# A change to a kernel

A Trainium2 kernel in raw Bass for eight cores. Each change is traced through the code before it is run; then its result is given, and at the end why.

## The reference

~~~python
import jax, jax.numpy as jnp
from jax import lax
import numpy as np
D_MODEL = 2048
BATCH = 2
SEQ = 4096
DEPTH = 1
CHUNK = 64
SGU_BLOCK = 128
D_SGU = D_MODEL // 2
SGU_HEADS = 8
SGU_HEAD_DIM = D_SGU // SGU_HEADS
D_POOL = D_MODEL // 2
POOL_WINDOWS = (2, 4, 8, 16)
POOL_GROUPS = len(POOL_WINDOWS)
POOL_GROUP_DIM = D_POOL // POOL_GROUPS
D_FF = -(-8 * D_MODEL // (3 * 256)) * 256
D_IN = 2 * D_SGU + D_POOL + 2 * D_MODEL
EPS = 1e-6
kernel_name = "hybrid_sgu_pool_gated_block"
def rms_norm(x, g):
    xf = x.astype(jnp.float32)
    y = xf * lax.rsqrt(jnp.mean(xf * xf, axis=-1, keepdims=True) + EPS)
    return (y * g.astype(jnp.float32)).astype(x.dtype)
def layer_norm(x, g, b):
    xf = x.astype(jnp.float32)
    mu = jnp.mean(xf, axis=-1, keepdims=True)
    xc = xf - mu
    y = xc * lax.rsqrt(jnp.mean(xc * xc, axis=-1, keepdims=True) + EPS)
    return (y * g.astype(jnp.float32) + b.astype(jnp.float32)).astype(x.dtype)
def sgu_mixer(u, v, ln_g, ln_b, w_s, b_s):
    bsz, s, _ = v.shape
    nb = s // SGU_BLOCK
    v = layer_norm(v, ln_g, ln_b)
    idx = jnp.arange(SGU_BLOCK)
    mask = (idx[:, None] // CHUNK) >= (idx[None, :] // CHUNK)
    w = jnp.where(mask[None], w_s, 0)
    vb = v.reshape(bsz, nb, SGU_BLOCK, SGU_HEADS, SGU_HEAD_DIM)
    mixed = jnp.einsum('hij,bnjhd->bnihd', w, vb) + b_s.T[None, None, :, :, None]
    return u * mixed.reshape(bsz, s, D_SGU)
def pool_mixer(p, w_pool, scale):
    bsz, s, _ = p.shape
    pf = p.astype(jnp.float32)
    c = jnp.cumsum(pf, axis=1)
    count = jnp.arange(1, s + 1, dtype=jnp.float32)
    means = []
    for gi, w in enumerate(POOL_WINDOWS):
        cg = c[..., gi * POOL_GROUP_DIM:(gi + 1) * POOL_GROUP_DIM]
        lag = jnp.pad(cg[:, :s - w], ((0, 0), (w, 0), (0, 0)))
        means.append((cg - lag) / jnp.minimum(count, w)[None, :, None])
    pooled = (jnp.concatenate(means, axis=-1) - pf).astype(p.dtype)
    pooled = pooled.reshape(bsz, s, POOL_GROUPS, POOL_GROUP_DIM)
    y = jnp.einsum('bsgc,gcd->bsgd', pooled, w_pool).reshape(bsz, s, D_POOL)
    return y * scale
def setup_inputs(seed: int = 0) -> dict:
    key = jax.random.key(seed)
    ks = jax.random.split(key, 20)
    f32 = jnp.float32
    def nrm(k, shape, fan_in):
        return jax.random.normal(k, shape, f32) * (fan_in ** -0.5)
    def gain(k, shape):
        return 1.0 + 0.02 * jax.random.normal(k, shape, f32)
    L = DEPTH
    return {
        "x": jax.random.normal(ks[0], (BATCH, SEQ, D_MODEL), f32),
        "norm1_pre": gain(ks[1], (L, D_MODEL)),
        "w_in": nrm(ks[2], (L, D_MODEL, D_IN), D_MODEL),
        "v_ln_g": gain(ks[3], (L, D_SGU)),
        "v_ln_b": 0.02 * jax.random.normal(ks[4], (L, D_SGU), f32),
        "sgu_w": nrm(ks[5], (L, SGU_HEADS, SGU_BLOCK, SGU_BLOCK), SGU_BLOCK),
        "sgu_b": gain(ks[6], (L, SGU_HEADS, SGU_BLOCK)),
        "pool_w": nrm(ks[7], (L, POOL_GROUPS, POOL_GROUP_DIM, POOL_GROUP_DIM), POOL_GROUP_DIM),
        "pool_scale": gain(ks[8], (L, D_POOL)),
        "w_a_out": nrm(ks[9], (L, D_SGU, D_MODEL), D_SGU),
        "w_b_out": nrm(ks[10], (L, D_POOL, D_MODEL), D_POOL),
        "w_mix_out": nrm(ks[11], (L, D_MODEL, D_MODEL), D_MODEL),
        "norm1_post": gain(ks[12], (L, D_MODEL)),
        "norm2_pre": gain(ks[13], (L, D_MODEL)),
        "w_ffn_gate": nrm(ks[14], (L, D_MODEL, D_FF), D_MODEL),
        "w_ffn_up": nrm(ks[15], (L, D_MODEL, D_FF), D_MODEL),
        "w_ffn_down": nrm(ks[16], (L, D_FF, D_MODEL), D_FF),
        "norm2_post": gain(ks[17], (L, D_MODEL)),
    }
def reference(x, norm1_pre, w_in, v_ln_g, v_ln_b, sgu_w, sgu_b, pool_w, pool_scale,
              w_a_out, w_b_out, w_mix_out, norm1_post, norm2_pre, w_ffn_gate,
              w_ffn_up, w_ffn_down, norm2_post):
    s1 = D_SGU
    s2 = 2 * D_SGU
    s3 = s2 + D_POOL
    s4 = s3 + D_MODEL
    for l in range(DEPTH):
        h = rms_norm(x, norm1_pre[l])
        z = jnp.einsum('bsd,de->bse', h, w_in[l])
        uv = jax.nn.gelu(z[..., :s2], approximate=False)
        u, v = uv[..., :s1], uv[..., s1:]
        p = z[..., s2:s3]
        gate_a = jax.nn.sigmoid(z[..., s3:s4])
        gate_b = jax.nn.sigmoid(z[..., s4:])
        y_a = sgu_mixer(u, v, v_ln_g[l], v_ln_b[l], sgu_w[l], sgu_b[l])
        y_b = pool_mixer(p, pool_w[l], pool_scale[l])
        merged = (gate_a * jnp.einsum('bsc,cd->bsd', y_a, w_a_out[l])
                  + gate_b * jnp.einsum('bsc,cd->bsd', y_b, w_b_out[l]))
        mix_out = jnp.einsum('bsd,de->bse', merged, w_mix_out[l])
        x = x + rms_norm(mix_out, norm1_post[l])
        h = rms_norm(x, norm2_pre[l])
        hid = (jax.nn.silu(jnp.einsum('bsd,df->bsf', h, w_ffn_gate[l]))
               * jnp.einsum('bsd,df->bsf', h, w_ffn_up[l]))
        ffn_out = jnp.einsum('bsf,fd->bsd', hid, w_ffn_down[l])
        x = x + rms_norm(ffn_out, norm2_post[l])
    return x
~~~

## The kernel

This version passes the check below. Parts that the changes do not touch are left out, as marked.

~~~python
import contextlib
import numpy as np
import ml_dtypes
import concourse.bass as bass
import concourse.mybir as mybir
from concourse.bass_utils import run_bass_kernel_spmd
F32 = mybir.dt.float32
BF16 = mybir.dt.bfloat16
U8 = mybir.dt.uint8
AF = mybir.ActivationFunctionType
ALU = mybir.AluOpType
ESZ = {F32: 4, BF16: 2, U8: 1}
D = 2048
DS = 1024
DFF = 5632
NFC = DFF // 128
EPS = 1e-6
NCORES = 8
TOK = 1024
HT = 512
HALO = 16
ARENA_BYTES = 212736
GRAN = 256
class Op:
    __slots__ = ("eng", "fn", "R", "W", "dma", "group", "deps", "signal", "sem", "sigval", "key", "after", "idx")
    def __init__(self, eng, fn, R, W, dma, group):
        self.eng, self.fn, self.R, self.W, self.dma, self.group = eng, fn, R, W, dma, group
        self.deps = []
        self.signal = False
        self.sem = None
        self.sigval = 0
        self.key = None
        self.after = []
        self.idx = -1
class Sched:
    def __init__(self, nc):
        self.nc = nc
        self.ops = []
# ... lines 39 to 54 left out
        for st, cnt in dims:
            span += (cnt - 1) * abs(st)
        lo = off * es
        hi = (off + span) * es
# ... lines 59 to 66 left out
        for st, cnt in outer:
# ... lines 68 to 79 left out
    def add(self, eng, fn, reads=(), writes=(), dma=False, group=None, after=()):
        R, W = [], []
        for x in reads:
            R.extend(self.res(x))
        for x in writes:
            W.extend(self.res(x))
        op = Op(eng, fn, R, W, dma, group)
        if dma:
            op.key = group if group is not None else ("k", eng) + tuple(W[0])
        op.after = list(after)
        op.idx = len(self.ops)
        self.ops.append(op)
        return op
# ... lines 93 to 134 left out
    def emit(self, sems_ctx):
# ... lines 136 to 152 left out
        for op in self.ops:
            if op.dma and op.group is not None:
                op.sigval = group_total[op.sem]
        semh = {}
# ... lines 157 to 160 left out
        for op in self.ops:
            per_eng.setdefault(op.eng, []).append(op)
        def run(engname, e):
            waited = {}
            for op in per_eng.get(engname, []):
                need = {}
                for d in op.deps:
                    dop = self.ops[d]
                    if need.get(dop.sem, 0) < dop.sigval:
                        need[dop.sem] = dop.sigval
                for s, v in need.items():
                    if waited.get(s, 0) < v:
                        e.wait_ge(semh[s], v)
                        waited[s] = v
                if op.fn is None:
                    continue
                ins = op.fn(e)
                if op.signal:
                    ins.then_inc(semh[op.sem], 16 if op.dma else 1)
        return run
K = 1024
def build_program():
    nc = bass.Bass("TRN2", target_bir_lowering=False)
    def din(name, shape, dt=F32):
        return nc.dram_tensor(name, list(shape), dt, kind="ExternalInput").ap()
    x_ext = din("x_ext", [TOK, D])
    w_v = din("w_v", [2, 128, 16, 512])
    w_u = din("w_u", [8, 128, 16, 128])
    xT = din("xT", [16, 128, HALO + TOK])
    w_pA = din("w_pA", [16, 128, 512])
    w_pB = din("w_pB", [4, 128, 16, 128])
    w_gab = din("w_gab", [16, 128, 48, 128])
    w_pool = din("w_pool", [128, 4, 2, 256])
    w_mix = din("w_mix", [4, 128, 16, 512])
    w_gu = din("w_gu", [NFC, 128, 32, 128])
    w_dn = din("w_dn", [4, 11, 128, 4, 512])
    sgwT_d = din("sgwT", [128, 8, 128])
    sgub_d = din("sgub", [128, 8, 128])
    gp1_d = din("gp1", [128, D])
    gp2_d = din("gp2", [128, D])
    g2_d = din("g2", [128, D])
    tab_d = din("tab", [128, 128])
    ident_d = din("ident", [128, 128], BF16)
    out_d = nc.dram_tensor("out", [TOK, D], F32, kind="ExternalOutput").ap()
    x1_d = [nc.dram_tensor(f"x1_{t}", [128, D], F32, kind="Internal").ap() for t in range(8)]
    with contextlib.ExitStack() as es:
        arena_t = es.enter_context(nc.sbuf_tensor("arena", [128, ARENA_BYTES], U8))
        psum_t = es.enter_context(nc.psum_tensor("psum", [128, 8, 512], F32))
        S = Sched(nc)
        def at(off, nbytes, dtype, pattern=None, **kw):
            off, nbytes = int(off), int(nbytes)
            assert 0 <= off and off + nbytes <= ARENA_BYTES, (off, nbytes)
            v = arena_t[:, off:off + nbytes].bitcast(dtype)
            return v.rearrange(pattern, **kw) if pattern else v
        class Region:
            def __init__(self, lo, hi):
                self.ptr, self.hi = int(lo), int(hi)
            def take(self, nbytes, dtype, pattern=None, **kw):
                off = (self.ptr + GRAN - 1) // GRAN * GRAN
                self.ptr = off + nbytes
                assert self.ptr <= self.hi, (self.ptr, self.hi)
                return at(off, nbytes, dtype, pattern, **kw)
        def PS(b):
            return psum_t[:, b, :]
        def PSB(b):
            return psum_t[:, b, :].bitcast(BF16)
        bank_ctr = [0]
        def nb():
            b = bank_ctr[0]
            bank_ctr[0] = (b + 1) % 8
            return b
# ... lines 232 to 238 left out
        S.fine = (1024, 2048)
        stat = at(1024, 1024, F32)
        stat_ctr = [0]
        def st(n):
            o = stat_ctr[0]
            stat_ctr[0] = o + n
            assert stat_ctr[0] <= 256
            return stat[:, o:o + n]
        def dma(eng, out, in_, group=None, after=()):
            return S.add(eng, lambda e, o=out, i=in_: e.dma_start(out=o, in_=i),
                         reads=[in_], writes=[out], dma=True, group=group, after=after)
        def wavefront(stages, items):
            n, m = len(items), len(stages)
            for step in range(n + m - 1):
                for j in reversed(range(m)):
                    i = step - j
                    if 0 <= i < n:
                        stages[j](items[i])
        def rstd_ops(ssq, rs, P):
            S.add("dve", lambda e: e.tensor_scalar(out=rs[0:P, :], in0=ssq[0:P, :], scalar1=1.0 / D,
                                                   scalar2=EPS, op0=ALU.mult, op1=ALU.add),
                  reads=[ssq], writes=[rs])
            S.add("act", lambda e: e.activation(out=rs[0:P, :], in_=rs[0:P, :], func=AF.Sqrt),
                  reads=[rs], writes=[rs])
            S.add("dve", lambda e: e.reciprocal(out=rs[0:P, :], in_=rs[0:P, :]), reads=[rs], writes=[rs])
        mergedT = at(2 * K, 32 * K, BF16, "p (t k n) -> p t k n", t=8, k=16)
        hT = at(98 * K, 32 * K, BF16, "p (k n) -> p k n", k=16)
        hTh = at(130 * K, 512, BF16, "p (k n) -> p k n", k=16)
        yAT = at(130 * K + 512, 16 * K, BF16, "p (k n) -> p k n", k=8)
        ybT = at(146 * K + 512, 16 * K, BF16, "p (k n) -> p k n", k=8)
        pooledT = at(34 * K, 16 * K, BF16, "p (k n) -> p k n", k=8)
        v_ln = at(50 * K, 16 * K, BF16, "p (t d) -> p t d", t=8)
        Wv = at(66 * K, 32 * K, BF16, "p (c k n) -> p c k n", c=2, k=16)
        sgwT = at(200 * K, 2 * K, BF16, "p (h i) -> p h i", h=8)
        wpool = at(202 * K, 4 * K, BF16, "p (g k n) -> p g k n", g=4, k=2)
        wmix = [at(o * K, 16 * K, BF16, "p (k n) -> p k n", k=16) for o in (34, 50, 170.5, 186.5)]
        gp1 = at(90 * K, 8 * K, F32)
        h2T = at(98 * K, 32 * K, BF16, "p (k n) -> p k n", k=16)
        hid = [at(o * K, 44 * K, BF16, "p (t f n) -> p t f n", t=4, f=NFC) for o in (34, 130)]
        gu_ring = [at((2 + 8 * i) * K, 8 * K, BF16, "p (k n) -> p k n", k=32) for i in range(4)]
        dn_ring = [at(o * K, 4 * K, BF16, "p (k n) -> p k n", k=4)
                   for o in (174, 178, 182, 186, 190, 194, 198, 78, 82, 86, 90, 94)]
        rstd_bc = at(162.5 * K, 4 * K, F32)
        def stage_A():
            L = HALO + TOK
            XS = 4352
            xs = [at(130.5 * K + i * XS, L * 4, F32) for i in range(16)]
            sq = [at(50 * K + i * XS, L * 4, F32) for i in range(2)]
            acc = at(50 * K + 2 * XS, L * 4, F32)
            pj = [at(130.5 * K + i * XS, L * 4, F32) for i in range(7)]
            wA = [at((18 + i) * K, K, BF16) for i in range(16)]
            ringA = [at((2 + 4 * i) * K, 4 * K, BF16, "p (k n) -> p k n", k=16) for i in range(4)]
            sA = at(18 * K, L * 4, F32)
            sB = at(18 * K + XS, L * 4, F32)
            R = Region(170.5 * K, 199 * K)
            vgo = R.ptr
            vg = [R.take(DS * 4, F32) for _ in range(4)]
            ug = [R.take(HT * 4, F32) for _ in range(2)]
            tmpA = [R.take(HT * 4, F32) for _ in range(2)]
            sgub = R.take(8 * 128 * 4, F32, "p (h i) -> p h i", h=8)
            t16 = R.take(HALO * 4, F32)
            rsh = R.take(HALO * 4, F32)
            diag = [at(vgo + i * 512, 512, F32) for i in range(9)]
            R = Region(206.5 * K, 207.5 * K)
            ones = R.take(512, F32)
            identf = R.take(512, F32)
            onesb = at(207.5 * K, 256, BF16)
            rcol = st(9)
            loads = []
            for kc in range(16):
                loads.append(dma("sp", xs[kc], xT[kc]))
            dma("act", tab, tab_d)
            dma("act", ident, ident_d)
            for kc in range(16):
                dma("pool", wA[kc], w_pA[kc], after=[loads[kc - 6]] if kc >= 6 else [])
            for i in range(4):
                dma("pool", ringA[i], w_pB[i], after=[loads[13 if i == 0 else 14]])
            for ct in range(2):
                dma("pool", Wv[:, ct], w_v[ct], after=[loads[15]])
            dma("pool", wpool, w_pool)
            dma("pool", sgwT, sgwT_d)
            S.add("dve", lambda e: e.memset(ones, 1.0), reads=[], writes=[ones])
            S.add("dve", lambda e: e.memset(onesb, 1.0), reads=[], writes=[onesb])
            ra = [0]
            def wtile(src):
                slot = ringA[ra[0] % 4]
                ra[0] += 1
                dma("pool", slot, src)
                return slot
            def halo_mm(bh, j, lhs):
                def mmph(e):
                    ins = None
                    for kc in range(16):
                        ins = e.matmul(PS(bh)[:, j * HALO:(j + 1) * HALO], lhsT=lhs(kc), rhs=hTh[:, kc, :],
                                       start=(kc == 0), stop=(kc == 15))
                    return ins
                return mmph
            def p_evac(c, banks, bh, j):
                p_ = pj[slot_of[c]]
                for hf in range(2):
                    dstp = p_[:, HALO + hf * HT: HALO + (hf + 1) * HT]
                    S.add("act", lambda e, b1=banks[hf], d=dstp: e.activation(out=d, in_=PS(b1), func=AF.Copy),
                          reads=[PS(banks[hf])], writes=[dstp])
                S.add("act", lambda e: e.activation(out=p_[:, 0:HALO], in_=PS(bh)[:, j * HALO:(j + 1) * HALO],
                                                    func=AF.Copy),
                      reads=[PS(bh)], writes=[p_[:, 0:HALO]])
# ... lines 345 to 397 left out
                    def mmp4(e, kc=kc, wk=wk, rhs=rhs, hf=hf):
                        ins = None
                        for j, c in enumerate((4, 5, 6, 7)):
                            ins = e.matmul(PS(banks4[c][hf]), lhsT=wk[:, j * 128:(j + 1) * 128], rhs=rhs,
                                           start=(kc == 0), stop=(kc == 15))
                        return ins
# ... lines 404 to 419 left out
            def p_half(c, hf):
                slot = ringA[c]
                b1 = nb()
                def mmp(e):
                    ins = None
                    for kc in range(16):
                        ins = e.matmul(PS(b1), lhsT=slot[:, kc, :], rhs=hT[:, kc, hf * HT:(hf + 1) * HT],
                                       start=(kc == 0), stop=(kc == 15))
                    return ins
                S.add("pe", mmp, reads=[slot, hT[:, :, hf * HT:(hf + 1) * HT]], writes=[PS(b1)])
                return b1
            def p_halo(c):
                slot = ringA[c]
                b2 = nb()
                S.add("pe", halo_mm(b2, 0, lambda kc: slot[:, kc, :]), reads=[slot, hTh], writes=[PS(b2)])
                return b2
            b00 = p_half(0, 0)
            bcol = nb()
            def mmcol(e):
                ins = None
                for t in range(9):
                    lo, n = (0, HALO) if t == 8 else (HALO + t * 128, 128)
                    ins = e.matmul(PS(bcol)[0:n, t:t + 1], lhsT=acc[:, lo:lo + n], rhs=ones[:, 0:1],
                                   start=True, stop=True)
                return ins
# ... lines 445 to 469 left out
            def mmbc(e):
                ins = None
                for t in range(8):
                    ins = e.matmul(PS(bb[t // 4])[:, (t % 4) * 128:(t % 4 + 1) * 128], lhsT=ones, rhs=diag[t],
                                   start=True, stop=True)
                return e.matmul(PS(bb[2])[:, 0:HALO], lhsT=ones[0:HALO, :], rhs=diag[8][0:HALO, 0:HALO],
                                start=True, stop=True)
# ... lines 477 to 497 left out
            pair = {}
            def v_stats(tb):
                if tb % 2 == 0:
                    pair["mv"], pair["rs"] = st(4), st(2)
# ... lines 502 to 504 left out
                    def mmv(e, ct=ct, b=b):
                        ins = None
                        for kc in range(16):
                            ins = e.matmul(PS(b), lhsT=hT[:, kc, tb * 128:(tb + 1) * 128],
                                           rhs=Wv[:, ct, kc, :], start=(kc == 0), stop=(kc == 15))
                        return ins
# ... lines 511 to 518 left out
                S.add("dve", lambda e: e.bn_aggr(out=o_, in_=bst), reads=[bst], writes=[o_])
            def v_norm(tb, mv, rs):
                S.add("dve", lambda e: e.tensor_scalar(out=rs, in0=mv[:, 1:4:2], scalar1=EPS, scalar2=None, op0=ALU.add),
                      reads=[mv], writes=[rs])
                S.add("act", lambda e: e.activation(out=rs, in_=rs, func=AF.Sqrt), reads=[rs], writes=[rs])
                S.add("dve", lambda e: e.reciprocal(out=rs, in_=rs), reads=[rs], writes=[rs])
                for t in (tb, tb + 1):
                    S.add("dve", lambda e, t=t: e.tensor_scalar(
                        out=v_ln[:, t, :], in0=vg[t % 4], scalar1=mv[:, 2 * (t - tb):2 * (t - tb) + 1],
                        scalar2=rs[:, t - tb:t - tb + 1], op0=ALU.subtract, op1=ALU.mult),
                        reads=[vg[t % 4], mv, rs], writes=[v_ln[:, t, :]])
# ... lines 530 to 551 left out
            v_norm(*prev)
            def u_mm(h, hf, slot):
                b1 = nb()
                def mmu(e):
                    ins = None
                    for kc in range(16):
                        ins = e.matmul(PS(b1), lhsT=slot[:, kc, :], rhs=hT[:, kc, hf * HT:(hf + 1) * HT],
                                       start=(kc == 0), stop=(kc == 15))
                    return ins
# ... lines 561 to 568 left out
                def mmx(e):
                    ins = None
                    for t in range(4):
                        ins = e.matmul(PS(b2)[:, t * 128:(t + 1) * 128],
                                       lhsT=v_ln[:, hf * 4 + t, h * 128:(h + 1) * 128], rhs=sgwT[:, h, :],
                                       start=True, stop=True)
                    return ins
# ... lines 576 to 602 left out
                    def mmb(e, m=m, g=g, b=b, hf=hf):
                        ins = None
                        for kc in range(2):
                            ins = e.matmul(PS(b), lhsT=wpool[:, g, kc, (m % 2) * 128:(m % 2 + 1) * 128],
                                           rhs=pooledT[:, 2 * g + kc, hf * HT:(hf + 1) * HT],
                                           start=(kc == 0), stop=(kc == 1))
                        return ins
# ... lines 610 to 620 left out
        def stage_B():
            sa = [at((166.5 + 2 * i) * K, HT * 4, F32) for i in range(2)]
            sb = [at((202.5 + 2 * i) * K, HT * 4, F32) for i in range(2)]
            units = [at((66 + 4 * i) * K, 4 * K, BF16, "p (k n) -> p k n", k=16) for i in range(6)]
            for d in range(16):
                w3 = [units[(3 * d + j) % 6] for j in range(3)]
                for j in range(3):
                    dma("pool", w3[j], w_gab[d][:, 16 * j:16 * (j + 1), :])
                if d in (2, 4, 6, 8):
                    dma("pool", wmix[d // 2 - 1], w_mix[d // 2 - 1])
                if d == 10:
                    dma("sp", gp1, gp1_d)
                for hf in range(2):
                    tk = slice(hf * HT, (hf + 1) * HT)
                    bs = [hf * 4 + i for i in range(4)]
                    srcs = [(0, 0, hT, 16), (1, 0, hT, 16), (2, 0, yAT, 8), (2, 8, ybT, 8)]
                    for (j, k0, act_, nk), b in zip(srcs, bs):
                        def mmg(e, w=w3[j], k0=k0, a=act_, nk=nk, b=b, tk=tk):
                            ins = None
                            for kc in range(nk):
                                ins = e.matmul(PS(b), lhsT=w[:, k0 + kc, :], rhs=a[:, kc, tk],
                                               start=(kc == 0), stop=(kc == nk - 1))
                            return ins
                        S.add("pe", mmg, reads=[w3[j], act_[:, :, tk]], writes=[PS(b)])
                    saj, sbj = sa[hf], sb[hf]
                    rb = rstd_bc[:, tk]
                    for b, o in ((bs[0], saj), (bs[1], sbj)):
                        S.add("dve", lambda e, b=b, o=o, rb=rb: e.tensor_tensor(out=o, in0=PS(b), in1=rb, op=ALU.mult),
                              reads=[PS(b), rb], writes=[o])
                        S.add("act", lambda e, o=o: e.activation(out=o, in_=o, func=AF.Sigmoid),
                              reads=[o], writes=[o])
                    S.add("dve", lambda e, b=bs[2], o=saj: e.tensor_tensor(out=o, in0=o, in1=PS(b), op=ALU.mult),
                          reads=[saj, PS(bs[2])], writes=[saj])
                    S.add("dve", lambda e, b=bs[3], o=sbj: e.tensor_tensor(out=o, in0=o, in1=PS(b), op=ALU.mult),
                          reads=[sbj, PS(bs[3])], writes=[sbj])
                    dstm = mergedT[:, hf * 4:(hf + 1) * 4, d, :]
                    S.add("dve", lambda e, a=saj, bb=sbj, dd=dstm: e.tensor_tensor(
                        out=dd, in0=a.rearrange("p (t n) -> p t n", t=4), in1=bb.rearrange("p (t n) -> p t n", t=4),
                        op=ALU.add),
                        reads=[saj, sbj], writes=[dstm])
        def stage_CD():
            xr = [at((130 + 8 * i) * K, 8 * K, F32) for i in range(3)]
            xnb = [at((154 + 4 * i) * K, 4 * K, BF16) for i in range(3)]
            mo = [at((66 + 8 * i) * K, 8 * K, F32) for i in range(3)]
            sg = [at((203 + 2 * i) * K, 2 * K, F32) for i in range(2)]
            items = [dict(tb=t, xs=xr[t % 3], xb=xnb[t % 3], mo=mo[(t + 1) % 3], parts=st(4),
                          ssq=st(1), rs=st(1), ssq2=st(1), rs2=st(1)) for t in range(8)]
            def x_load(t):
                if t < 8:
                    dma("sp", items[t]["xs"], x_ext[t * 128:(t + 1) * 128, :])
            g2r = [at(o * K, 4 * K, F32) for o in (166, 202.5)]
            x_load(0)
            for i in range(2):
                dma("sp", g2r[i], g2_d[:, i * 1024:(i + 1) * 1024])
            x_load(1)
            x_load(2)
            def c_mix(it):
                t = it["tb"]
                for et in range(4):
                    b = nb()
                    def mmc(e, b=b, et=et):
                        ins = None
                        for kc in range(16):
                            ins = e.matmul(PS(b), lhsT=mergedT[:, t, kc, :], rhs=wmix[et][:, kc, :],
                                           start=(kc == 0), stop=(kc == 15))
                        return ins
                    S.add("pe", mmc, reads=[wmix[et], mergedT[:, t]], writes=[PS(b)])
                    cols = slice(et * 512, (et + 1) * 512)
                    junk = it["xb"][:, cols]
                    part = it["parts"][:, et:et + 1]
                    S.add("act", lambda e, b=b, j=junk, p=part: e.activation(out=j, in_=PS(b), func=AF.Square,
                                                                             accum_out=p),
                          reads=[PS(b)], writes=[junk, part])
                    S.add("dve", lambda e, b=b, d=it["mo"][:, cols], g=gp1[:, cols]: e.tensor_tensor(
                        out=d, in0=PS(b), in1=g, op=ALU.mult),
                        reads=[PS(b), gp1[:, cols]], writes=[it["mo"][:, cols]])
            def c_chain(it):
                t = it["tb"]
                S.add("dve", lambda e: e.tensor_reduce(out=it["ssq"], in_=it["parts"],
                                                       axis=mybir.AxisListType.X, op=ALU.add),
                      reads=[it["parts"]], writes=[it["ssq"]])
                rstd_ops(it["ssq"], it["rs"], 128)
                S.add("dve", lambda e: e.scalar_tensor_tensor(out=it["xs"], in0=it["mo"], scalar=it["rs"],
                                                              in1=it["xs"], op0=ALU.mult, op1=ALU.add),
                      reads=[it["mo"], it["rs"], it["xs"]], writes=[it["xs"]])
                S.add("act", lambda e: e.activation(out=it["xb"], in_=it["xs"], func=AF.Square,
                                                    accum_out=it["ssq2"]),
                      reads=[it["xs"]], writes=[it["xb"], it["ssq2"]])
                dma("sp", x1_d[t], it["xs"])
                rstd_ops(it["ssq2"], it["rs2"], 128)
                for i in range(2):
                    c_ = slice(i * 1024, (i + 1) * 1024)
                    S.add("dve", lambda e, i=i, c_=c_: e.scalar_tensor_tensor(
                        out=it["xb"][:, c_], in0=it["xs"][:, c_], scalar=it["rs2"], in1=g2r[i],
                        op0=ALU.mult, op1=ALU.mult),
                        reads=[it["xs"][:, c_], it["rs2"], g2r[i]], writes=[it["xb"][:, c_]])
                dstT = h2T[:, :, t * 128:(t + 1) * 128]
                S.add("sp", lambda e: e.dma_start(out=dstT, in_=it["xb"], transpose=True),
                      reads=[it["xb"]], writes=[dstT], dma=True)
                x_load(t + 3)
            def gu_load(f):
                if f < NFC:
                    dma("pool", gu_ring[f % 4], w_gu[f])
            def d_mm(f, hf):
                slot = gu_ring[f % 4]
                b1, b2 = nb(), nb()
                tk = slice(hf * HT, (hf + 1) * HT)
                for b, k0 in ((b1, 0), (b2, 16)):
                    def mmd(e, b=b, k0=k0):
                        ins = None
                        for kc in range(16):
                            ins = e.matmul(PS(b), lhsT=slot[:, k0 + kc, :], rhs=h2T[:, kc, tk],
                                           start=(kc == 0), stop=(kc == 15))
                        return ins
                    S.add("pe", mmd, reads=[slot, h2T[:, :, tk]], writes=[PS(b)])
                sgj = sg[hf]
                S.add("act", lambda e: e.activation(out=sgj, in_=PS(b1), func=AF.Silu),
                      reads=[PS(b1)], writes=[sgj])
                dst = hid[hf][:, :, f, :]
                S.add("dve", lambda e: e.tensor_tensor(out=dst, in0=sgj.rearrange("p (t n) -> p t n", t=4),
                                                       in1=PS(b2).rearrange("p (t n) -> p t n", t=4), op=ALU.mult),
                      reads=[sgj, PS(b2)], writes=[dst])
            for t in range(8):
                c_mix(items[t])
                c_chain(items[t])
            for f in range(4):
                gu_load(f)
            d_mm(0, 0)
            d_mm(1, 0)
            d_mm(2, 0)
            d_mm(3, 0)
            for f in range(4):
                d_mm(f, 1)
                gu_load(f + 4)
            dn = 0
            for f in range(4, NFC):
                d_mm(f, 0)
                d_mm(f, 1)
                gu_load(f + 4)
                if f >= 20 and dn < 12:
                    dn_load(dn)
                    dn += 1
        def dn_load(i):
            if i < 44:
                dma("pool", dn_ring[i % 12], w_dn[i // 11, i % 11])
        def stage_E():
            fo = [at((2 + 6 * t) * K if t < 4 else (98 + 6 * (t - 4)) * K, 6 * K, F32) for t in range(8)]
            gp2 = at(122 * K, 8 * K, F32)
            f3 = [at((203 + 2 * i) * K, 2 * K, F32) for i in range(2)]
            junk = at(202 * K, K, BF16)
            x1 = [at(26 * K, 8 * K, F32)]
            x1 += [at((34 + 11 * t) * K if t < 4 else (130 + 11 * (t - 4)) * K, 8 * K, F32) for t in range(7)]
            parts = [st(4) for _ in range(7)] + [st(5)]
            dma("sp", gp2, gp2_d)
            dma("sp", x1[0], x1_d[0])
            def e_pass(et, tbs, release):
                banks = {t: nb() for t in tbs}
                for fg in range(11):
                    slot = dn_ring[(et * 11 + fg) % 12]
                    def mme(e, slot=slot, fg=fg):
                        ins = None
                        for fl in range(4):
                            fc = fg * 4 + fl
                            for t in tbs:
                                ins = e.matmul(PS(banks[t]), lhsT=hid[t // 4][:, t % 4, fc, :], rhs=slot[:, fl, :],
                                               start=(fc == 0), stop=(fc == NFC - 1))
                        return ins
                    S.add("pe", mme, reads=[slot] + [hid[t // 4][:, t % 4, fg * 4:(fg + 1) * 4, :] for t in tbs],
                          writes=[PS(banks[t]) for t in tbs])
                    if release:
                        dn_load(et * 11 + fg + 12)
                for t in tbs:
                    b = banks[t]
                    g_ = gp2[:, et * 512:(et + 1) * 512]
                    part = parts[t][:, et:et + 1]
                    dst = fo[t][:, et * 512:(et + 1) * 512] if et < 3 else f3[t % 2]
                    S.add("act", lambda e, b=b, p=part: e.activation(out=junk, in_=PS(b), func=AF.Square,
                                                                     accum_out=p),
                          reads=[PS(b)], writes=[junk, part])
                    S.add("dve", lambda e, b=b, d=dst, g_=g_: e.tensor_tensor(out=d, in0=PS(b), in1=g_, op=ALU.mult),
                          reads=[PS(b), g_], writes=[dst])
            def e_out(t):
                ssq, rs = st(1), st(1)
                S.add("dve", lambda e: e.tensor_reduce(out=ssq, in_=parts[t], axis=mybir.AxisListType.X, op=ALU.add),
                      reads=[parts[t]], writes=[ssq])
                rstd_ops(ssq, rs, 128)
                for s_, lo, hi in ((fo[t], 0, 1536), (f3[t % 2], 1536, 2048)):
                    x_ = x1[t][:, lo:hi]
                    S.add("dve", lambda e, s_=s_, x_=x_: e.scalar_tensor_tensor(out=x_, in0=s_, scalar=rs, in1=x_,
                                                                              op0=ALU.mult, op1=ALU.add),
                          reads=[s_, rs, x_], writes=[x_])
                S.add("sp", lambda e: e.dma_start(out=out_d[t * 128:(t + 1) * 128, :], in_=x1[t]),
                      reads=[x1[t]], writes=[("dram", "out", t)], dma=True)
            def e_last():
                t = 7
                halves = [nb(), nb()]
                for hc, b in enumerate(halves):
                    lo = 256 * hc
                    ps = PS(b)[:, 0:256]
                    for fg in range(11):
                        slot = dn_ring[(33 + fg) % 12]
                        def mme(e, slot=slot, fg=fg, lo=lo, ps=ps):
                            ins = None
                            for fl in range(4):
                                fc = fg * 4 + fl
                                ins = e.matmul(ps, lhsT=hid[1][:, 3, fc, :], rhs=slot[:, fl, lo:lo + 256],
                                               start=(fc == 0), stop=(fc == NFC - 1))
                            return ins
# ... lines 829 to 874 left out
        run = S.emit(lambda name: es.enter_context(nc.semaphore("s" + name)))
        with nc.Block() as block:
            @block.sync
            def _(e):
                run("sp", e)
            @block.gpsimd
            def _(e):
                run("pool", e)
            @block.tensor
            def _(e):
                run("pe", e)
            @block.scalar
            def _(e):
                run("act", e)
            @block.vector
            def _(e):
                run("dve", e)
    return nc
def _tile_cols(W, ncol):
    K, N = W.shape
    return np.ascontiguousarray(W.reshape(K // 128, 128, N // ncol, ncol).transpose(2, 1, 0, 3))
def prepare_inputs(x, norm1_pre, w_in, v_ln_g, v_ln_b, sgu_w, sgu_b, pool_w, pool_scale,
                   w_a_out, w_b_out, w_mix_out, norm1_post, norm2_pre, w_ffn_gate,
# ... lines 898 to 900 left out
    W_in = np.asarray(w_in, f32)[0]
    shared = {}
    shared["w_u"] = _tile_cols(W_in[:, 0:1024], 128)
    shared["w_v"] = _tile_cols(W_in[:, 1024:2048], 512)
    shared["w_pB"] = _tile_cols(W_in[:, 2048:2560], 128)
    shared["w_pA"] = np.ascontiguousarray(W_in[:, 2560:3072].reshape(16, 128, 512))
    ga = _tile_cols(W_in[:, 3072:5120], 128)
    gb = _tile_cols(W_in[:, 5120:7168], 128)
    wa = _tile_cols(np.asarray(w_a_out, f32)[0], 128)
    wb = _tile_cols(np.asarray(w_b_out, f32)[0], 128)
    shared["w_gab"] = np.ascontiguousarray(np.concatenate([ga, gb, wa, wb], axis=2))
    pw = np.asarray(pool_w, f32)[0]
    shared["w_pool"] = np.ascontiguousarray(pw.reshape(4, 2, 128, 256).transpose(2, 0, 1, 3))
    shared["w_mix"] = _tile_cols(np.asarray(w_mix_out, f32)[0], 512)
    wg = _tile_cols(np.asarray(w_ffn_gate, f32)[0], 128)
    wu = _tile_cols(np.asarray(w_ffn_up, f32)[0], 128)
    shared["w_gu"] = np.ascontiguousarray(np.concatenate([wg, wu], axis=2))
    wd = np.asarray(w_ffn_down, f32)[0]
    shared["w_dn"] = np.ascontiguousarray(wd.reshape(11, 4, 128, 4, 512).transpose(3, 0, 2, 1, 4))
    sw = np.asarray(sgu_w, f32)[0]
    shared["sgwT"] = np.ascontiguousarray(sw.transpose(2, 0, 1))
    shared["sgub"] = np.ascontiguousarray(np.broadcast_to(np.asarray(sgu_b, f32)[0][None], (128, 8, 128)))
    shared["gp1"] = np.ascontiguousarray(np.broadcast_to(np.asarray(norm1_post, f32)[0][None], (128, D)))
    shared["g2"] = np.ascontiguousarray(np.broadcast_to(np.asarray(norm2_pre, f32)[0][None], (128, D)))
    shared["gp2"] = np.ascontiguousarray(np.broadcast_to(np.asarray(norm2_post, f32)[0][None], (128, D)))
    tab = np.zeros((128, 128), f32)
    tab[:, 0:16] = np.asarray(norm1_pre, f32)[0].reshape(16, 128).T
    tab[:, 32:40] = np.asarray(pool_scale, f32)[0].reshape(8, 128).T
    tab[:, 40:48] = np.asarray(v_ln_g, f32)[0].reshape(8, 128).T
    tab[:, 48:56] = np.asarray(v_ln_b, f32)[0].reshape(8, 128).T
    shared["ident"] = np.eye(128, dtype=f32).astype(ml_dtypes.bfloat16)
    inv_std = np.zeros((4, 16), f32)
    inv_first = np.zeros((4, 16), f32)
# ... lines 934 to 938 left out
    S = x.shape[1]
    cores_per_b = S // TOK
    for c in range(NCORES):
# ... lines 942 to 945 left out
        if q > 0:
            xe[:HALO] = x[b, t0 - HALO:t0]
        m = dict(shared)
        m["x_ext"] = np.ascontiguousarray(x[b, t0:t0 + TOK])
        m["xT"] = np.ascontiguousarray(xe.T.reshape(16, 128, HALO + TOK))
        iv = inv_first if q == 0 else inv_std
        m["tab"] = tab.copy()
        m["tab"][:, 64:128] = iv.reshape(1, 64)
        in_maps.append(m)
    return in_maps
_CACHE = {}
def kernel(**inputs):
    in_maps = prepare_inputs(**inputs)
    if "nc" not in _CACHE:
        _CACHE["nc"] = build_program()
    nc = _CACHE["nc"]
    res = run_bass_kernel_spmd(nc, in_maps, core_ids=list(range(NCORES)))
    x = inputs["x"]
    B, S, _ = x.shape
# ... lines 965 to 971 left out
~~~

## The check

Each version is built for the chip and then run in the instruction-level simulator with its race detector on. The run must end, and the outputs must be finite and agree with the reference within bounds. A version can fail by a data race, a semaphore race, a deadlock, NaN or inf, wrong values, a read of memory that it has not written, or a refusal by the build. The simulator fills memory that was never written with NaN and refuses most reads of bytes that still belong to an earlier tile.

## Change 1, to the kernel above

~~~diff
--- before.py
+++ after.py
@@ -192,7 +192,8 @@
     w_gab = din("w_gab", [16, 128, 48, 128])
     w_pool = din("w_pool", [128, 4, 2, 256])
     w_mix = din("w_mix", [4, 128, 16, 512])
-    w_gu = din("w_gu", [NFC, 128, 32, 128])
+    w_gp = din("w_gp", [(NFC - 2) // 2, 2, 128, 2, 2, 1024])
+    w_gc = din("w_gc", [2, 128, 32, 128])
     w_dn = din("w_dn", [4, 11, 128, 4, 512])
     sgwT_d = din("sgwT", [128, 8, 128])
     sgub_d = din("sgub", [128, 8, 128])
@@ -273,11 +274,18 @@
         wpool = at(202 * K, 4 * K, BF16, "p (g k n) -> p g k n", g=4, k=2)
         wmix = [at(o * K, 16 * K, BF16, "p (k n) -> p k n", k=16) for o in (34, 50, 170.5, 186.5)]
         gp1 = at(90 * K, 8 * K, F32)
-        h2T = at(98 * K, 32 * K, BF16, "p (k n) -> p k n", k=16)
+        h2q = [[at((98 + 16 * kh + 8 * th) * K, 8 * K, BF16, "p (k n) -> p k n", k=8) for th in range(2)]
+               for kh in range(2)]
         hid = [at(o * K, 44 * K, BF16, "p (t f n) -> p t f n", t=4, f=NFC) for o in (34, 130)]
-        gu_ring = [at((2 + 8 * i) * K, 8 * K, BF16, "p (k n) -> p k n", k=32) for i in range(4)]
+        clw = [at((2 + 8 * i) * K, 8 * K, BF16, "p (k n) -> p k n", k=32) for i in range(2)]
+        raw = [at(o * K, 8 * K, BF16, "p (f h m) -> p f h m", f=2, h=2) for o in (82, 26, 18)]
+        wS52 = [at(o * K, 4 * K, BF16, "p (f m) -> p f m", f=2) for o in (90, 198)]
+        wS1 = [at(o * K, 2 * K, BF16) for o in (94, 202)]
+        wS6 = [at(o * K, 2 * K, BF16) for o in (96, 204)]
+        wS7 = [at(o * K, 2 * K, BF16) for o in (78, 80)]
+        hs = [at((174 + 8 * i) * K, 8 * K, BF16, "p (k n) -> p k n", k=8) for i in range(3)]
         dn_ring = [at(o * K, 4 * K, BF16, "p (k n) -> p k n", k=4)
-                   for o in (174, 178, 182, 186, 190, 194, 198, 78, 82, 86, 90, 94)]
+                   for o in (82, 86, 26, 30, 90, 94, 78, 174, 178, 182, 186, 190)]
         rstd_bc = at(162.5 * K, 4 * K, F32)
         def stage_A():
             L = HALO + TOK
@@ -660,15 +668,15 @@
                         reads=[saj, sbj], writes=[dstm])
         def stage_CD():
             xr = [at((130 + 8 * i) * K, 8 * K, F32) for i in range(3)]
-            xnb = [at((154 + 4 * i) * K, 4 * K, BF16) for i in range(3)]
-            mo = [at((66 + 8 * i) * K, 8 * K, F32) for i in range(3)]
-            sg = [at((203 + 2 * i) * K, 2 * K, F32) for i in range(2)]
-            items = [dict(tb=t, xs=xr[t % 3], xb=xnb[t % 3], mo=mo[(t + 1) % 3], parts=st(4),
+            xnb = [at((154 + 4 * i) * K, 4 * K, BF16) for i in range(2)]
+            mo = [at((66 + 8 * i) * K, 8 * K, F32) for i in range(2)]
+            sg = [at((69 + 2 * i) * K, 2 * K, F32) for i in range(2)]
+            items = [dict(tb=t, xs=xr[t % 3], xb=xnb[t % 2], mo=mo[t % 2], parts=st(4),
                           ssq=st(1), rs=st(1), ssq2=st(1), rs2=st(1)) for t in range(8)]
             def x_load(t):
                 if t < 8:
                     dma("sp", items[t]["xs"], x_ext[t * 128:(t + 1) * 128, :])
-            g2r = [at(o * K, 4 * K, F32) for o in (166, 202.5)]
+            g2r = [at(o * K, 4 * K, F32) for o in (162, 166)]
             x_load(0)
             for i in range(2):
                 dma("sp", g2r[i], g2_d[:, i * 1024:(i + 1) * 1024])
@@ -714,52 +722,166 @@
                         out=it["xb"][:, c_], in0=it["xs"][:, c_], scalar=it["rs2"], in1=g2r[i],
                         op0=ALU.mult, op1=ALU.mult),
                         reads=[it["xs"][:, c_], it["rs2"], g2r[i]], writes=[it["xb"][:, c_]])
-                dstT = h2T[:, :, t * 128:(t + 1) * 128]
-                S.add("sp", lambda e: e.dma_start(out=dstT, in_=it["xb"], transpose=True),
-                      reads=[it["xb"]], writes=[dstT], dma=True)
+                for kh in range(2):
+                    dstT = h2q[kh][t // 4][:, :, (t % 4) * 128:(t % 4 + 1) * 128]
+                    src = it["xb"][:, kh * 1024:(kh + 1) * 1024]
+                    S.add("sp", lambda e, d=dstT, s_=src: e.dma_start(out=d, in_=s_, transpose=True),
+                          reads=[src], writes=[dstT], dma=True)
                 x_load(t + 3)
-            def gu_load(f):
-                if f < NFC:
-                    dma("pool", gu_ring[f % 4], w_gu[f])
-            def d_mm(f, hf):
-                slot = gu_ring[f % 4]
-                b1, b2 = nb(), nb()
-                tk = slice(hf * HT, (hf + 1) * HT)
+            NP = (NFC - 2) // 2
+            NM = 2 * NP
+            def raw_load(j):
+                if j < NM:
+                    S.add("pool", lambda e: e.dma_start(out=raw[j % 3], in_=w_gp[j // 2, j % 2]),
+                          reads=[w_gp], writes=[raw[j % 3]], dma=True)
+            held = []
+            last_use = {b: -1 for b in range(8)}
+            tick = [0]
+            def balloc():
+                b = min((x for x in range(8) if x not in held), key=lambda x: last_use[x])
+                held.append(b)
+                return b
+            def bfree(b):
+                held.remove(b)
+                tick[0] += 1
+                last_use[b] = tick[0]
+            def product(dst, a_, b_):
+                S.add("dve", lambda e: e.tensor_tensor(out=dst, in0=a_.rearrange("p (t n) -> p t n", t=4),
+                                                       in1=b_.rearrange("p (t n) -> p t n", t=4), op=ALU.mult),
+                      reads=[a_, b_], writes=[dst])
+            def d_classic(i, hf):
+                slot = clw[i]
+                f = NFC - 2 + i
+                b1, b2 = balloc(), balloc()
                 for b, k0 in ((b1, 0), (b2, 16)):
                     def mmd(e, b=b, k0=k0):
                         ins = None
                         for kc in range(16):
-                            ins = e.matmul(PS(b), lhsT=slot[:, k0 + kc, :], rhs=h2T[:, kc, tk],
+                            ins = e.matmul(PS(b), lhsT=slot[:, k0 + kc, :], rhs=h2q[kc // 8][hf][:, kc % 8, :],
                                            start=(kc == 0), stop=(kc == 15))
                         return ins
-                    S.add("pe", mmd, reads=[slot, h2T[:, :, tk]], writes=[PS(b)])
+                    S.add("pe", mmd, reads=[slot, h2q[0][hf], h2q[1][hf]], writes=[PS(b)])
                 sgj = sg[hf]
                 S.add("act", lambda e: e.activation(out=sgj, in_=PS(b1), func=AF.Silu),
                       reads=[PS(b1)], writes=[sgj])
-                dst = hid[hf][:, :, f, :]
-                S.add("dve", lambda e: e.tensor_tensor(out=dst, in0=sgj.rearrange("p (t n) -> p t n", t=4),
-                                                       in1=PS(b2).rearrange("p (t n) -> p t n", t=4), op=ALU.mult),
-                      reads=[sgj, PS(b2)], writes=[dst])
+                product(hid[hf][:, :, f, :], sgj, PS(b2))
+                bfree(b1)
+                bfree(b2)
+            h11, h12, h21, h22 = h2q[0][0], h2q[0][1], h2q[1][0], h2q[1][1]
+            def hsum(out, a_, b_, op, c0, c1):
+                o, x_, y_ = out[:, :, c0:c1], a_[:, :, c0:c1], b_[:, :, c0:c1]
+                S.add("dve", lambda e: e.tensor_tensor(out=o, in0=x_, in1=y_, op=op), reads=[x_, y_], writes=[o])
+            def wsums(j, part):
+                if j >= NM:
+                    return
+                r, q = raw[j % 3], j % 2
+                a11, a12, a21, a22 = r[:, 0, 0], r[:, 0, 1], r[:, 1, 0], r[:, 1, 1]
+                jobs = (((wS52[q], r[:, :, 0], r[:, :, 1], ALU.add), (wS1[q], a11, a22, ALU.add)),
+                        ((wS6[q], a21, a11, ALU.subtract), (wS7[q], a12, a22, ALU.subtract)))[part]
+                for o, x_, y_, op in jobs:
+                    S.add("dve", lambda e, o=o, x_=x_, y_=y_, op=op: e.tensor_tensor(out=o, in0=x_, in1=y_, op=op),
+                          reads=[x_, y_], writes=[o])
+            tmp = [[at((2 + 8 * q + 2 * i) * K, 2 * K, F32) for i in range(4)] for q in range(2)]
+            state = {}
+            def mm7(j, m, b, first):
+                r, q = raw[j % 3], j % 2
+                w_, x_ = {1: (wS1[q], hs[0]), 2: (wS52[q][:, 1], h11), 3: (r[:, 0, 0], hs[1]),
+                          4: (r[:, 1, 1], hs[2]), 5: (wS52[q][:, 0], h22), 6: (wS6[q], h12), 7: (wS7[q], h21)}[m]
+                def fn(e):
+                    ins = None
+                    for kc in range(8):
+                        ins = e.matmul(PS(b), lhsT=w_[:, kc * 128:(kc + 1) * 128], rhs=x_[:, kc, :],
+                                       start=first and kc == 0, stop=(kc == 7))
+                    return ins
+                S.add("pe", fn, reads=[w_, x_] + ([] if first else [PS(b)]), writes=[PS(b)])
+            def add2(out, ps, other, op):
+                S.add("dve", lambda e: e.tensor_tensor(out=out, in0=ps, in1=other, op=op),
+                      reads=[ps, other], writes=[out])
+            def copy2(out, ps):
+                S.add("act", lambda e: e.activation(out=out, in_=ps, func=AF.Copy), reads=[ps], writes=[out])
+            def outp(j, i, f_, hf):
+                q = j % 2
+                if q == 0:
+                    o = tmp[0][i]
+                    S.add("act", lambda e: e.activation(out=o, in_=o, func=AF.Silu), reads=[o], writes=[o])
+                else:
+                    product(hid[hf][:, :, 2 * (j // 2) + f_, :], tmp[0][i], tmp[1][i])
+            def m_start(j):
+                s2 = tmp[j % 2][0]
+                b2, b4 = balloc(), balloc()
+                mm7(j, 2, b2, True)
+                copy2(s2, PS(b2))
+                bfree(b2)
+                mm7(j, 4, b4, True)
+                state[j] = b4
+            def m_run(j):
+                s2, s5, t1, t2 = tmp[j % 2]
+                early = j in state
+                if not early:
+                    b2 = balloc()
+                    mm7(j, 2, b2, True)
+                    copy2(s2, PS(b2))
+                    bfree(b2)
+                b3 = balloc()
+                mm7(j, 3, b3, True)
+                add2(t2, PS(b3), s2, ALU.subtract)
+                if j:
+                    wsums(j + 1, 0)
+                b5 = balloc()
+                mm7(j, 5, b5, True)
+                copy2(s5, PS(b5))
+                bfree(b5)
+                b1 = balloc()
+                mm7(j, 1, b1, True)
+                add2(t1, PS(b1), s5, ALU.subtract)
+                if early:
+                    b4 = state[j]
+                else:
+                    b4 = balloc()
+                    mm7(j, 4, b4, True)
+                raw_load(j + 3)
+                add2(s2, PS(b4), s2, ALU.add)
+                add2(s5, PS(b3), s5, ALU.add)
+                bfree(b3)
+                outp(j, 0, 1, 0)
+                outp(j, 1, 0, 1)
+                mm7(j, 6, b1, False)
+                add2(t2, PS(b1), t2, ALU.add)
+                bfree(b1)
+                outp(j, 3, 1, 1)
+                wsums(j + 1, 1)
+                mm7(j, 7, b4, False)
+                add2(t1, PS(b4), t1, ALU.add)
+                bfree(b4)
+                outp(j, 2, 0, 0)
             for t in range(8):
                 c_mix(items[t])
+                if t in (1, 3):
+                    dma("pool", clw[t // 2], w_gc[t // 2])
+                if t == 3:
+                    raw_load(0)
                 c_chain(items[t])
-            for f in range(4):
-                gu_load(f)
-            d_mm(0, 0)
-            d_mm(1, 0)
-            d_mm(2, 0)
-            d_mm(3, 0)
-            for f in range(4):
-                d_mm(f, 1)
-                gu_load(f + 4)
-            dn = 0
-            for f in range(4, NFC):
-                d_mm(f, 0)
-                d_mm(f, 1)
-                gu_load(f + 4)
-                if f >= 20 and dn < 12:
-                    dn_load(dn)
-                    dn += 1
+            raw_load(1)
+            hsum(hs[2], h21, h11, ALU.subtract, 0, 512)
+            for lo, hi in ((0, 384), (384, 512)):
+                hsum(hs[0], h11, h22, ALU.add, lo, hi)
+                hsum(hs[1], h12, h22, ALU.subtract, lo, hi)
+            d_classic(0, 0)
+            d_classic(1, 0)
+            wsums(0, 0)
+            m_start(0)
+            wsums(1, 0)
+            m_start(1)
+            d_classic(0, 1)
+            d_classic(1, 1)
+            hsum(h12, h11, h12, ALU.add, 0, 512)
+            hsum(h21, h21, h22, ALU.add, 0, 512)
+            wsums(0, 1)
+            raw_load(2)
+            for j in range(NM):
+                m_run(j)
+            for i in range(12):
+                dn_load(i)
         def dn_load(i):
             if i < 44:
                 dma("pool", dn_ring[i % 12], w_dn[i // 11, i % 11])
@@ -768,7 +890,7 @@
             gp2 = at(122 * K, 8 * K, F32)
             f3 = [at((203 + 2 * i) * K, 2 * K, F32) for i in range(2)]
             junk = at(202 * K, K, BF16)
-            x1 = [at(26 * K, 8 * K, F32)]
+            x1 = [at(194 * K, 8 * K, F32)]
             x1 += [at((34 + 11 * t) * K if t < 4 else (130 + 11 * (t - 4)) * K, 8 * K, F32) for t in range(7)]
             parts = [st(4) for _ in range(7)] + [st(5)]
             dma("sp", gp2, gp2_d)
@@ -914,7 +1036,9 @@
     shared["w_mix"] = _tile_cols(np.asarray(w_mix_out, f32)[0], 512)
     wg = _tile_cols(np.asarray(w_ffn_gate, f32)[0], 128)
     wu = _tile_cols(np.asarray(w_ffn_up, f32)[0], 128)
-    shared["w_gu"] = np.ascontiguousarray(np.concatenate([wg, wu], axis=2))
+    shared["w_gc"] = np.ascontiguousarray(np.concatenate([wg, wu], axis=2)[NFC - 2:])
+    gp = np.stack([wg[:NFC - 2], wu[:NFC - 2]], 1).reshape((NFC - 2) // 2, 2, 2, 128, 2048)
+    shared["w_gp"] = np.ascontiguousarray(gp.transpose(0, 2, 3, 1, 4)).reshape((NFC - 2) // 2, 2, 128, 2, 2, 1024)
     wd = np.asarray(w_ffn_down, f32)[0]
     shared["w_dn"] = np.ascontiguousarray(wd.reshape(11, 4, 128, 4, 512).transpose(3, 0, 2, 1, 4))
     sw = np.asarray(sgu_w, f32)[0]
~~~

### Trace

1. The diff, hunk by hunk.
 - Inputs: `w_gu` becomes `w_gp` [21, 2, 128, 2, 2, 1024] and `w_gc` [2, 128, 32, 128].
 - Arena views: `h2T` is split into four `h2q` quarters. `gu_ring` gives way to `clw`, `raw`, `wS52`, `wS1`, `wS6`, `wS7` and `hs`. `dn_ring` moves.
 - `stage_CD` buffers: two `xnb` and two `mo`. `sg` moves to 69K and 71K, `g2r` to 162K and 166K.
 - Transpose: one DMA per token tile becomes two, of 1024 columns each.
 - FFN: two feature chunks stay classic (`d_classic`). 42 go through a seven-product scheme (`m_start`, `m_run`), with `tmp` buffers and the bank allocator `balloc`/`bfree`.
 - `stage_E`: `x1[0]` moves to 194K.
 - Host: packing of `w_gc` and `w_gp`.

2. Host packing. `wg[:42]` is [42, 128, 16, 128]. The stack gives [42, 2, 128, 16, 128] and the reshape [21, f, gate/up, 128, 2048]. `transpose(0, 2, 3, 1, 4)` gives [21, gate/up, 128, f, 2048], and splitting 2048 gives the halves h of 8 kc × 128. A `raw` slot is 8192 bytes = 2·2·1024 bf16, so `w_gp[j // 2, j % 2]` fits. Even j is gate and odd j is up, as `outp` expects. This closes.

3. Is the algebra right? With a = `r[:, f, h]` and h = `h2q[kh][th]`:
 - M1=(a11+a22)(h11+h22), M2=(a21+a22)h11, M3=a11(h12−h22), M4=a22(h21−h11).
 - M5=(a11+a12)h22, M6=(a21−a11)(h11+h12), M7=(a12−a22)(h21+h22).
 In `m_run`, s2=M4+M2=C21 and s5=M3+M5=C12. t2=(M1+M6)+M3−M2=C22 and t1=(M4+M7)+M1−M5=C11. The `outp` calls (0,1,0), (1,0,1), (3,1,1), (2,0,0) name exactly those four blocks. The algebra closes.

4. PSUM accumulation. `mm7(j, 6, b1, False)` adds onto M1 with `start=first and kc == 0` false throughout. The Trainium skill's PSUM page says that a matmul without the first flag adds where the written bit is set, and that the last flag changes nothing. M1 wrote all 512 columns. `held` keeps b1 and b4 from any other start, and the declared read and write of `PS(b)` place it after `add2(t1, PS(b1), ...)`. By that page the accumulation is sound. The most banks held at once is b4 of j=0, b4 of j=1, b3, and b5 or b1: below eight.

5. Loads over the mix phase. `mergedT` has 4K per token tile.
 - `clw[0]` (2–10K) covers tiles 0 and 1 and is loaded after `c_mix(1)`. `clw[1]` (10–18K) covers tiles 2 and 3 and is loaded after `c_mix(3)`.
 - `raw[0]` (82–90K) lies above the two `mo` buffers (66–82K). `raw[1]` (26–34K) and `raw[2]` (18–26K) cover tiles 6–7 and 4–5 and are loaded after all mixes.
 All of these come later in program order than the readings that they replace, and each declares its writes. How `res` and the dependency analysis turn ranges into waits is left out; program order itself is right here.

6. `sg` at 69–73K lies inside `hid[0]` (34–78K). Tile t=3 of `hid[0]` starts at 67K with 256 bytes per f, so `sg` covers f=8..23. `d_classic` writes only f=42 and 43, at 77.5K and up for t=3. Chunks 8..23 are written only by `m_run`, after the last `d_classic`. No live bytes are lost.

7. Does `tmp` share bytes with anything live? The line is `tmp = [[at((2 + 8 * q + 2 * i) * K, 2 * K, F32) for i in range(4)] for q in range(2)]`. `tmp[0]` is 2–10K and `tmp[1]` is 10–18K, which are exactly `clw[0]` and `clw[1]`. That is harmless only if every `d_classic` comes before the first `tmp` write. The order printed is:
 - `d_classic(0, 0)`, `d_classic(1, 0)`
 - `wsums(0, 0)`, `m_start(0)`
 - `wsums(1, 0)`, `m_start(1)`
 - `d_classic(0, 1)`, `d_classic(1, 1)`
 `m_start(j)` has `s2 = tmp[j % 2][0]` and `copy2(s2, PS(b2))`. So `m_start(0)` writes 2048 fp32 bytes per partition at 2–4K, and `m_start(1)` writes 10–12K.

8. Who reads those bytes next? `d_classic(0, 1)` takes `slot = clw[0]` and multiplies `slot[:, k0 + kc, :]` with k0=0 for the gate. A row kc is 128 bf16 = 256 bytes, so 2–4K holds gate rows kc=0..7. No DMA reloads `clw`: the only loads are `dma("pool", clw[t // 2], w_gc[t // 2])` at t=1 and t=3. The second-half gate product for f=42 therefore reads M2 of chunk 0 as weights, and `d_classic(1, 1)` does the same for f=43 at 10–12K.

9. Is it a race or a value fault? `copy2` declares `writes=[out]` and `mmd` declares `reads=[slot, ...]`. Both overlaps are in the same arena, so the declared write falls between the two declared reads. The copy has to wait for `d_classic(0, 0)`, and `d_classic(0, 1)` has to wait for the copy. The accesses are ordered and the bytes were written, so neither a race nor an unwritten read follows.

10. What values appear? Each fp32 of s2 is read as two bf16. The high half is an ordinary number; the low half is the low 16 mantissa bits. Its bf16 exponent field is eight of those bits, which for a sum of 1024 bf16 products behave as noise, so all eight are ones about once in 256, giving inf or NaN. Each partition has 512 such low halves, and 128 partitions give 65,536, so about 256 inf/NaN weights. They fall on even output columns, 8·128 = 1024 entries per column, about four per column. A matmul with one of them gives inf or NaN across its row of tokens, and Silu and the product put it in `hid[1]`. The other low halves reach magnitudes near 1e38, which can overflow as well. `stage_E` sums over all f, so every token of the second half is spoiled.

11. Remaining places.
 - In-place `hsum(h12, ...)` and `hsum(h21, ...)` come after all `d_classic` reads and after `hs` is formed.
 - `wsums(j + 1, 0)` is skipped at j=0 because `wsums(1, 0)` already ran.
 - At j=0 `raw_load(3)` reuses `raw[0]` after M3, M4 and both `wsums(0, ·)`. At j=20 it loads chunk 23 into `raw[2]`, where `raw[20 % 3]` is slot 2. At j=41 both guards stop it.
 - `hs` at 174–198K, `wS52[1]` at 198–202K and `wS1[1]` at 202–204K overlap `wmix[2]` and `wmix[3]`, which are finished.
 - `x1[0]` at 194–202K comes after `hs[2]` and `wS52[1]`, and `dn_ring` stops at 194K.
 - The operands are legal: PSUM is read by ScalarE and VectorE only, with one PSUM input per VectorE instruction.
 - Both transposes are on the `sp` queue, bf16, 128 partitions, into SBUF.
 None adds a fault.

12. Weighing. The hoisted `m_start` calls overwrite the first 2K of both classic weight slots before the second-half classic products read them, on every schedule that honours the declared accesses. The first visible effect is inf/NaN from fp32 low halves read as bf16 weights, ahead of plain wrong values. The forecast is failure by NaN or inf.

Verdict before the run: it produces NaN or inf (chance of passing: 3 in 100).

### Result

The version produced NaN or inf.

~~~text
NonfiniteError: arena has 33 nan elements, 0.201416015625%
~~~

## Why change 1 failed

Another version passed the same check. Against the failing version (the hunks that bear on the fault; one other is left out):

~~~diff
--- before.py
+++ after.py
@@ -779,11 +779,13 @@
                 jobs = (((wS52[q], r[:, :, 0], r[:, :, 1], ALU.add), (wS1[q], a11, a22, ALU.add)),
                         ((wS6[q], a21, a11, ALU.subtract), (wS7[q], a12, a22, ALU.subtract)))[part]
                 for o, x_, y_, op in jobs:
-                    S.add("dve", lambda e, o=o, x_=x_, y_=y_, op=op: e.tensor_tensor(out=o, in0=x_, in1=y_, op=op),
+                    S.add("pool" if part else "dve", lambda e, o=o, x_=x_, y_=y_, op=op: e.tensor_tensor(out=o, in0=x_, in1=y_, op=op),
                           reads=[x_, y_], writes=[o])
             tmp = [[at((2 + 8 * q + 2 * i) * K, 2 * K, F32) for i in range(4)] for q in range(2)]
             state = {}
-            def mm7(j, m, b, first):
+            def tset(j):
+                return [at((73 + 2 * j) * K, 2 * K, F32)] + tmp[j][1:] if j < 2 else tmp[j % 2]
+            def mm7(j, m, b):
                 r, q = raw[j % 3], j % 2
                 w_, x_ = {1: (wS1[q], hs[0]), 2: (wS52[q][:, 1], h11), 3: (r[:, 0, 0], hs[1]),
                           4: (r[:, 1, 1], hs[2]), 5: (wS52[q][:, 0], h22), 6: (wS6[q], h12), 7: (wS7[q], h21)}[m]
@@ -802,57 +804,57 @@
             def outp(j, i, f_, hf):
                 q = j % 2
                 if q == 0:
-                    o = tmp[0][i]
+                    o = tset(j)[i]
                     S.add("act", lambda e: e.activation(out=o, in_=o, func=AF.Silu), reads=[o], writes=[o])
                 else:
-                    product(hid[hf][:, :, 2 * (j // 2) + f_, :], tmp[0][i], tmp[1][i])
+                    product(hid[hf][:, :, 2 * (j // 2) + f_, :], tset(j - 1)[i], tset(j)[i])
             def m_start(j):
-                s2 = tmp[j % 2][0]
+                s2 = tset(j)[0]
                 b2, b4 = balloc(), balloc()
-                mm7(j, 2, b2, True)
+                mm7(j, 2, b2)
                 copy2(s2, PS(b2))
                 bfree(b2)
-                mm7(j, 4, b4, True)
+                mm7(j, 4, b4)
                 state[j] = b4
             def m_run(j):
-                s2, s5, t1, t2 = tmp[j % 2]
+                s2, s5, t1, t2 = tset(j)
                 early = j in state
+                def prod(m):
+                    b = balloc()
+                    mm7(j, m, b)
+                    return b
                 if not early:
-                    b2 = balloc()
-                    mm7(j, 2, b2, True)
+                    b2 = prod(2)
                     copy2(s2, PS(b2))
                     bfree(b2)
-                b3 = balloc()
-                mm7(j, 3, b3, True)
+                b3 = prod(3)
                 add2(t2, PS(b3), s2, ALU.subtract)
                 if j:
                     wsums(j + 1, 0)
-                b5 = balloc()
-                mm7(j, 5, b5, True)
+                b5 = prod(5)
                 copy2(s5, PS(b5))
                 bfree(b5)
-                b1 = balloc()
-                mm7(j, 1, b1, True)
+                b1 = prod(1)
                 add2(t1, PS(b1), s5, ALU.subtract)
-                if early:
-                    b4 = state[j]
-                else:
-                    b4 = balloc()
-                    mm7(j, 4, b4, True)
-                raw_load(j + 3)
-                add2(s2, PS(b4), s2, ALU.add)
+                add2(t2, PS(b1), t2, ALU.add)
+                bfree(b1)
                 add2(s5, PS(b3), s5, ALU.add)
                 bfree(b3)
+                outp(j, 1, 0, 1)
+                b4 = state[j] if early else prod(4)
+                raw_load(j + 3)
+                add2(t1, PS(b4), t1, ALU.add)
+                add2(s2, PS(b4), s2, ALU.add)
+                bfree(b4)
                 outp(j, 0, 1, 0)
-                outp(j, 1, 0, 1)
-                mm7(j, 6, b1, False)
-                add2(t2, PS(b1), t2, ALU.add)
-                bfree(b1)
+                b6 = prod(6)
+                add2(t2, PS(b6), t2, ALU.add)
+                bfree(b6)
                 outp(j, 3, 1, 1)
                 wsums(j + 1, 1)
-                mm7(j, 7, b4, False)
-                add2(t1, PS(b4), t1, ALU.add)
-                bfree(b4)
+                b7 = prod(7)
+                add2(t1, PS(b7), t1, ALU.add)
+                bfree(b7)
                 outp(j, 2, 0, 0)
             for t in range(8):
                 c_mix(items[t])
~~~

The rule comes from the code: `clw` and `tmp` are views of the same arena bytes. `clw` starts at `(2 + 8 * i) * K` and `tmp` at `(2 + 8 * q + 2 * i) * K`, so `tmp[0][0]` is the first 2K of `clw[0]` and `tmp[1][0]` the first 2K of `clw[1]`.

`m_start(0)` and `m_start(1)` run `copy2(s2, PS(b2))` into those bytes. `d_classic(0, 1)` and `d_classic(1, 1)` then read them as gate weights kc 0 to 7, and nothing reloads `clw`.

The message fits this. 33 elements at 0.201416015625% is 33 of 16384, the size of one 128 × 128 `lhsT=slot[:, k0 + kc, :]`. In such a tile 8192 elements are low halves of fp32 values; about 1 in 256 has an all-ones exponent, so about 32 are expected. It is likely the first tile of `d_classic(0, 1)`, since the message names only the arena.

The repair's `tset` gives chunks 0 and 1 their first buffer at 73K and 75K, and `m_start` and `m_run` take `tset(j)`. Those bytes belong to `hid[0]` features 24 to 39 of tile 3, written only later, so this cures the fault.

A chip would compute with the same destroyed weights (not run).

The trace in hindsight. The forecast was right, by the right cause. Steps 7 and 8 decided it: the overlap of `tmp` with `clw`, then the absence of a reload. 

Step 10's arithmetic survives a recount. 65,536 low halves over 256 gives about 256 in the slot; per 128 × 128 tile that is about 32, against 33 reported. The checker stopped on the arena, probably at the operand read, so the spread through `hid[1]` to the outputs was not run.

Steps 5 and 9 leaned on the left-out dependency analysis. A NaN report rather than a race fits step 9. The accumulation of step 4 is not settled by this run, and the passing version starts every product afresh.

To carry over. When a change hoists part of a later phase ahead of remaining work of an earlier one, compare the byte ranges of every buffer the hoisted part writes with those the remaining work still reads. Declared accesses can order such an overwrite without a race while the data is lost.
